# A change to a kernel

A Trainium2 kernel in Tile for eight cores. Each change is traced through the code before it is run; then its result is given, and at the end why.

## The inputs

From the reference program:

~~~python
D_MODEL = 1024
BATCH = 1
SEQ = 512
DEPTH = 1
HEAD_DIM = 64
N_META = 16
BLOCK_Q = 128
PAD = BLOCK_Q - N_META
SEG_BLOCKS = 8
SUB = 64
RWKV_HEADS = 6
SB_HEADS = 5
FOX_HEADS = 5
RWKV_W = RWKV_HEADS * HEAD_DIM
SB_W = SB_HEADS * HEAD_DIM
FOX_W = FOX_HEADS * HEAD_DIM
DECAY_RANK = 64
ICLR_RANK = 64
N_BRANCH = 3
SHIFT_W = 3 * RWKV_W + DECAY_RANK + ICLR_RANK
REST_W = 3 * SB_W + 3 * FOX_W + FOX_HEADS + N_BRANCH * D_MODEL
D_IN = SHIFT_W + REST_W
N_GROUPS = 4
EXPERTS_PER_GROUP = 4
N_EXPERTS = N_GROUPS * EXPERTS_PER_GROUP
TOP_K = 2
D_EXPERT = 256
NORM_EPS = 1e-6
RWKV_LN_EPS = 64e-5
NEG_INF = -1e30
kernel_name = "hybrid_rwkv7_stickbreak_fox_hiermoe"
~~~

The reference program's inputs, by name, type and shape, before any split over the cores:

~~~text
x: bfloat16 [1, 512, 1024]
meta_tokens: bfloat16 [16, 1024]
norm1_g: bfloat16 [1, 1024]
w_in: bfloat16 [1, 1024, 6277]
rwkv_mu: bfloat16 [1, 1280]
rwkv_w_up: bfloat16 [1, 64, 384]
rwkv_w0: bfloat16 [1, 384]
rwkv_a_up: bfloat16 [1, 64, 384]
rwkv_a0: bfloat16 [1, 384]
rwkv_k_k: bfloat16 [1, 6, 64]
rwkv_k_a: bfloat16 [1, 6, 64]
rwkv_r_k: bfloat16 [1, 6, 64]
rwkv_ln_g: bfloat16 [1, 384]
rwkv_ln_b: bfloat16 [1, 384]
fox_f_b: bfloat16 [1, 5]
fox_q_g: bfloat16 [1, 64]
fox_k_g: bfloat16 [1, 64]
w_p_rwkv: bfloat16 [1, 384, 1024]
w_p_sb: bfloat16 [1, 320, 1024]
w_p_fox: bfloat16 [1, 320, 1024]
w_out: bfloat16 [1, 1024, 1024]
norm2_g: bfloat16 [1, 1024]
moe_wg: bfloat16 [1, 1024, 4]
moe_bg: bfloat16 [1, 4]
moe_we: bfloat16 [1, 1024, 16]
moe_be: bfloat16 [1, 16]
moe_w_gate: bfloat16 [1, 16, 1024, 256]
moe_w_up: bfloat16 [1, 16, 1024, 256]
moe_w_down: bfloat16 [1, 16, 256, 1024]
~~~

## The kernel

This version passes the check below. Parts that the changes do not touch are left out, as marked.

~~~python
import numpy as np
import ml_dtypes
import concourse.bass as bass
from concourse import mybir
ALU = mybir.AluOpType
ACT = mybir.ActivationFunctionType
AXL = mybir.AxisListType
BF = mybir.dt.bfloat16
F16 = mybir.dt.float16
F32 = mybir.dt.float32
F32R = mybir.dt.float32r
MESH = ("core_a", "core_b", "hbm")
# ... lines 13 to 44 left out
def kernel(tc, ins, outs):
    nc = tc.nc
    V, S, PE, GP, SY = nc.vector, nc.scalar, nc.tensor, nc.gpsimd, nc.sync
    def dump(name, ap):
        if DBG:
            d = nc.dram_tensor("dbg_" + name, list(ap.shape), ap.dtype)
            nc.sync.dma_start(out=d[:], in_=ap)
    pid = nc.partition_id()
    W = ins["w_in"]
# ... lines 54 to 56 left out
    with tc.sbuf_pool(name="keep", bufs=1) as keep, tc.psum_pool(name="psum", bufs=1) as psum:
        def P1(shape, dt=F32, bufs=4):
            return psum.tile(shape, dt, name="p1", tag="p1", bufs=bufs)
        def table(i):
            ins_ = S.add_instruction(mybir.InstLoadActFuncSet(
                act_func_set_id=i, name=nc.get_next_instruction_name(), engine=mybir.EngineType.Activation))
            return ins_
        def P2(shape, dt=F32):
            return psum.tile(shape, dt, name="p2", tag="p2", bufs=2)
        cb = keep.tile([128, cnp.shape[1]], BF, name="cb")
# ... lines 67 to 72 stand in the diff
        x2 = ins["x"][0]
        for j in range(5):
            t = keep.tile([128, 1024], BF, name=f"xs{j}")
            xs.append(t)
        prow = keep.tile([16, 128], BF, name="prow")
        SY.dma_start(out=cb[:, 0:n_id], in_=cdram[:, 0:n_id])
        GP.dma_start(out=prow[0:8, :], in_=ins["norm1_g"][0].rearrange("(k p) -> k p", p=128))
        S.dma_start(out=xs[0][0:16, :], in_=ins["meta_tokens"][:, :])
        SY.dma_start(out=xs[0][16:128, :], in_=x2[0:112, :])
        S.dma_start(out=xs[1][:], in_=x2[112:240, :])
        SY.dma_start(out=xs[2][:], in_=x2[240:368, :])
        SY.dma_start(out=xs[3][:], in_=x2[368:496, :])
        SY.dma_start(out=xs[4][0:16, :], in_=x2[496:512, :])
        GP.dma_start(out=prow[8:16, :], in_=ins["norm2_g"][0].rearrange("(k p) -> k p", p=128))
        ident = C("ident")
        id32 = keep.tile([128, 128], F32, name="id32")
        blkr = keep.tile([128, 128], F32R, name="blkr")
        idh = keep.tile([128, 128], F16, name="idh")
        epsb = keep.tile([128, 2], F32, name="epsb")
        ss = keep.tile([128, 5], F32, name="ss")
        onesf = keep.tile([128, 2], F32, name="onesf")
        onesb = keep.tile([64, 1], BF, name="onesb")
        GP.memset(onesf[:], 1.0)
        GP.memset(onesb[:], 1.0)
        GP.memset(ss[:], 1.0)
        GP.memset(epsb[:, 0:1], EPS)
# ... lines 99 to 138 stand in the diff
            SY.dma_start(out=wp[64:128, 3:8], in_=ins["w_p_fox"][0].rearrange("(r p) c -> p r c", p=64))
            SY.dma_start(out=wout[:], in_=ins["w_out"][0].rearrange("(k p) c -> p k c", p=128))
            SY.dma_start(out=wr[:, :, 0:4], in_=ins["moe_wg"][0].rearrange("(k p) c -> p k c", p=128))
# ... lines 142 to 152 stand in the diff
        def tk(ap):
            return ap.rearrange("p (s f) -> p s f", f=64)
        def proj(wt):
            ps = P2([128, 2, 512])
            for h in range(2):
                for k in range(8):
                    PE.matmul(ps[:, h, 0:264], lhsT=wt[:, k, :], rhs=xT[:, k, 264 * h:264 * h + 264],
                              start=(k == 0), stop=(k == 7))
            return ps
        def gates():
            for b in range(3):
                ps = P1([128, 512])
                for k in range(8):
                    PE.matmul(ps[:], lhsT=wgt[:, b, k, :], rhs=xT[:, k, 16:528], start=(k == 0), stop=(k == 7))
                S.copy(pay[:, :, 64 + 64 * b:128 + 64 * b], tk(ps[:]))
        def rwkv_arm(pool):
# ... lines 169 to 198 stand in the diff
            smask = T([128, 9, 64], F32, "smask")
            GP.memset(smask[:], 1.0)
            GP.memset(smask[:, :, 0:1], 0.0)
            def half(t, a=0):
# ... lines 203 to 217 stand in the diff
            tc.keep_in_program_order(table(2))
            S.activation(wa2[0:64, :], uw[0:64, 48:576], ACT.Tanh)
            V.tensor_copy(wa2[64:128, :], uw[64:128, 48:576])
            uk = shifted("k", 1, wk)
            sq = pool.tile([128, 528], F32R, name="sq", tag="qa")
            S.activation(sq[:], uk[:, 48:576], ACT.Square, scale=pc[:, 6:7])
            psw = P2([128, 2, 512])
            for h in range(2):
                PE.matmul(psw[:, h, 0:264], lhsT=wup[0:64, :], rhs=wa2[0:64, 264 * h:264 * h + 264], start=True, stop=True)
            psa = P2([128, 2, 512])
            for h in range(2):
                PE.matmul(psa[:, h, 0:264], lhsT=wup[64:128, :], rhs=wa2[64:128, 264 * h:264 * h + 264], start=True, stop=True)
            ld = T([128, 576], F32, "ld")
            sa = T([128, 576], F32, "sa")
            GP.memset(ld[:, 0:48], 0.0)
            GP.memset(sa[:, 0:48], 0.0)
            S.activation(half(ld, 48), psw[:, :, 0:264], ACT.Sigmoid, bias=pc[:, 4:5])
            S.activation(half(sa, 48), psa[:, :, 0:264], ACT.Sigmoid, bias=pc[:, 5:6])
            L = T([128, 576], F32, "L")
            V.tensor_tensor_scan(L[:], data0=smask[:].rearrange("p a b -> p (a b)"), data1=ld[:], initial=0.0, op0=ALU.mult, op1=ALU.add)
            E = T([128, 9, 65], F32, "E")
            Gi = T([128, 9, 64], F32, "Gi")
            GP.memset(E[:, :, 0:1], 1.0)
            cst = float(np.exp(-0.5))
            tc.keep_in_program_order(table(6))
            S.activation(E[:, :, 1:65], c3(L), ACT.Exp, scale=-cst)
            S.activation(Gi[:], c3(L), ACT.Exp, scale=cst)
            psn = P2([128, 2, 512])
            for h in range(2):
                PE.matmul(psn[:, h, 0:264], lhsT=blkr[:], rhs=sq[:, 264 * h:264 * h + 264], start=True, stop=True)
            nrm = pool.tile([128, 528], F32, name="nrm", tag="qb")
            V.tensor_scalar(half(nrm), psn[:, :, 0:264], 1e-24, None, op0=ALU.max)
            S.activation(nrm[:], nrm[:], ACT.Ln)
            S.activation(nrm[:], nrm[:], ACT.Exp, scale=-0.5)
            kk = T([128, 576], F32, "kk")
            GP.memset(kk[:, 0:48], 0.0)
            V.scalar_tensor_tensor(kk[:, 48:576], in0=uk[:, 48:576], scalar=pc[:, 6:7], in1=nrm[:], op0=ALU.mult, op1=ALU.mult)
# ... lines 255 to 261 stand in the diff
            V.tensor_tensor(bkt[:, :, 0, :], in0=c3(bv), in1=Gi[:], op=ALU.mult)
            S.copy(bkt[64:128, :, 2, :], bkt[64:128, :, 0, :].bitcast(F32))
            kp = T([128, 576], F32, "kp")
            V.tensor_scalar(kp[:], sa[:], pc[:, 7:8], pd[:, 4:5], op0=ALU.mult, op1=ALU.add)
            V.tensor_tensor(kp[:], in0=kp[:], in1=uk[:], op=ALU.mult)
            V.tensor_tensor(bkt[:, :, 1, :], in0=c3(kp), in1=Gi[:], op=ALU.mult)
            ur = shifted("r", 0, wrr)
            GP.tensor_tensor(art[:, :, 1, :], in0=c3(ur), in1=E[:, :, 1:65], op=ALU.mult)
            rk = T([128, 512], F32R, "rk")
# ... lines 271 to 294 stand in the diff
                for h in range(2):
                    pg = P1([128, 3, 128])
# ... lines 297 to 310 stand in the diff
            for h in range(2):
                GP.tensor_copy(Q0[H[h]], GA[H[h], :, h, 0:64])
# ... lines 313 to 359 stand in the diff
                    c1 = min(c0 + 3, g1)
                    n = c1 - c0
                    pw = P1([128, 3, 128])
                    for c in range(c0, c1):
                        for h in range(2):
                            PE.matmul(pw[H[h], c - c0, :], lhsT=TTc[g][H[h], c - g0, :], rhs=X[H[h], c, :], start=True, stop=True)
                    S.copy(Wt[:, c0:c1, :], pw[:, 0:n, 0:64])
                    for h in range(2):
                        V.tensor_copy(UV[H[h], c0:c1, H[h]], pw[H[h], 0:n, 64:128])
# ... lines 369 to 372 left out
            for c0, c1 in G5:
                n = c1 - c0
                pm = P1([128, 5, 64])
# ... lines 376 to 388 stand in the diff
                    S.copy(SS[:, 1, :], pS[:])
                else:
                    PE.matmul(pS[:], lhsT=MT[:, c, :], rhs=SS[:, c, :], start=False, stop=True)
                    V.scalar_tensor_tensor(SS[:, c + 1, :], in0=SS[:, c, :].bitcast(F32), scalar=E[:, c, 64:65], in1=pS[:], op0=ALU.mult, op1=ALU.add)
            Y = T([128, 512], F32R, "Y")
            Yf = Y[:].bitcast(F32)
            ysq = T([128, 512], F32R, "ysq")
            mean = T([128, 512], F32, "mean")
# ... lines 397 to 408 stand in the diff
                pmu = P1([128, 2, 256])
                PE.matmul(pmu[:, 0], lhsT=blkr[:], rhs=Y[:, u], start=True, stop=True)
                PE.matmul(pmu[:, 1], lhsT=blkr[:], rhs=rk[:, u], start=True, stop=True)
                pe2 = P1([128, 256])
                PE.matmul(pe2[:], lhsT=blkr[:], rhs=ysq[:, u], start=True, stop=True)
                S.activation(msq[:, u], pmu[:, 0], ACT.Square, scale=1.0 / 64)
                V.scalar_tensor_tensor(mean[:, u], in0=pmu[:, 0], scalar=-1.0 / 64, in1=Yf[:, u], op0=ALU.mult, op1=ALU.add)
# ... lines 416 to 435 stand in the diff
            GP.dma_start(out=pr[1:2, 64:128], in_=ins["fox_k_g"][:, :])
# ... lines 437 to 443 stand in the diff
            V.tensor_copy(pc[:], pp[:, 0:2])
            V.tensor_scalar(pc[:, 0:1], pc[:, 0:1], 0.125, None, op0=ALU.mult)
            hi = slice(64, 128)
# ... lines 447 to 452 stand in the diff
            nq = T([128, 512], F32, "nq")
            def half(t, rows):
                return t[rows, :].rearrange("p (a b) -> p a b", a=2)
            al = slice(0, 128)
            ps = proj(wkk)
            S.activation(half(sqk, al), ps[:, :, 0:264], ACT.Square)
            V.tensor_copy(half(kT, lo), ps[lo, :, 0:264])
            psq = P1([128, 512])
            for k in range(8):
                PE.matmul(psq[:], lhsT=wq[:, k, :], rhs=xT[:, k, 16:528], start=(k == 0), stop=(k == 7))
            S.activation(sqq[:], psq[:], ACT.Square)
            V.tensor_scalar(qT[lo, :], psq[lo, :], 0.125, None, op0=ALU.mult)
            psn = P2([128, 2, 512])
            for h in range(2):
                PE.matmul(psn[:, h, 0:264], lhsT=blkr[:], rhs=sqk[:, 264 * h:264 * h + 264], start=True, stop=True)
            psm = P1([128, 512])
            PE.matmul(psm[:], lhsT=blkr[:], rhs=sqq[:], start=True, stop=True)
            S.activation(half(nk, hi), psn[hi, :, 0:264], ACT.Ln, scale=1.0 / 64, bias=epsb[hi, 0:1])
# ... lines 471 to 486 stand in the diff
            V.scalar_tensor_tensor(fa[:], in0=fl[:], scalar=-1.0, in1=fl[:], op0=ALU.mult, op1=ALU.min)
            S.activation(fa[:], fa[:], ACT.Exp)
            S.activation(fa[:], fa[:], ACT.Ln, bias=1.0)
            lf = T([128, 5], F32, "lf")
            V.scalar_tensor_tensor(lf[:], in0=fl[:], scalar=0.0, in1=fa[:], op0=ALU.min, op1=ALU.subtract)
            cum32 = T([128, 528], F32, "cum32")
            GP.tensor_copy(cum32[:], C("cum"))
            pcu = P2([128, 2, 512])
            for h in range(2):
                js = [j for j in range(5) if 128 * j < 264 * (h + 1)]
                for j in js:
                    nt = 128 if j < 4 else 16
                    a = max(128 * j, 264 * h)
                    PE.matmul(pcu[0:1, h, a - 264 * h:264], lhsT=lf[0:nt, j:j + 1],
                              rhs=cum32[0:nt, a - 128 * j:264 * (h + 1) - 128 * j], start=(j == 0), stop=(j == js[-1]))
            fkh = T([1, 2, 264], F16, "fkh")
            fkl = T([1, 2, 264], F16, "fkl")
            V.tensor_scalar(fkh[:], pcu[0:1, :, 0:264], -1.0, None, op0=ALU.mult)
            V.scalar_tensor_tensor(fkl[:], in0=pcu[0:1, :, 0:264], scalar=-1.0, in1=fkh[:], op0=ALU.mult, op1=ALU.subtract)
            fkhf = fkh[:].rearrange("p a b -> p (a b)")
# ... lines 507 to 513 stand in the diff
            smk = C("sbmask")
            def diag(j):
                if j == 0:
# ... lines 517 to 520 left out
            def sb_log(j):
                nt = 128 if j < 4 else 16
                q0 = q0s[j]
                z = P1([128, 512])
                PE.matmul(z[0:nt, q0:512], lhsT=kT[lo, 128 * j:128 * j + nt], rhs=qT[lo, q0:512], start=True, stop=True)
                az = pool.tile([128, 512], F32, name="az", tag="az", bufs=2)
                S.activation(az[0:nt, q0:], z[0:nt, q0:], ACT.Abs)
                S.activation(az[0:nt, q0:], az[0:nt, q0:], ACT.Exp, scale=-1.0)
                S.activation(az[0:nt, q0:], az[0:nt, q0:], ACT.Ln, bias=1.0)
                V.scalar_tensor_tensor(sp[0:nt, j, q0:], in0=z[0:nt, q0:], scalar=0.0, in1=az[0:nt, q0:], op0=ALU.max, op1=ALU.add)
                d0, d1, dm = diag(j)
                GP.tensor_tensor(sp[0:nt, j, d0:d1], in0=sp[0:nt, j, d0:d1], in1=dm, op=ALU.mult)
            def sb_weight(j):
                nt = 128 if j < 4 else 16
                q0 = q0s[j]
                z = P1([128, 512])
                PE.matmul(z[0:nt, q0:512], lhsT=kT[lo, 128 * j:128 * j + nt], rhs=qT[lo, q0:512], start=True, stop=False)
                PE.matmul(z[0:nt, q0:512], lhsT=C("trineg")[0:nt, 0:nt], rhs=sp[0:nt, j, q0:512], start=False, stop=(j == 4))
                for m in range(j + 1, 5):
                    nm_ = 128 if m < 4 else 16
                    PE.matmul(z[0:nt, q0s[m]:512], lhsT=C("neg1")[0:nm_, 0:nt], rhs=sp[0:nm_, m, q0s[m]:512], start=False, stop=(m == 4))
                S.activation(At[0:nt, j, q0:], z[0:nt, q0:], ACT.Exp)
                d0, d1, dm = diag(j)
                GP.tensor_tensor(At[0:nt, j, d0:d1], in0=At[0:nt, j, d0:d1], in1=dm, op=ALU.mult)
            pTs = T([128, 4, 5, 128], F16, "pTs")
            def fox(t):
                kl = 144 + 128 * t
# ... lines 548 to 554 stand in the diff
                    PE.matmul(s[:, m0:b], lhsT=ident, rhs=C("maskneg")[:, m0 - (kl - 128):b - (kl - 128)], start=False, stop=True)
                nm = pool.tile([128, 1], F32, name="nm", tag="nm", bufs=2)
                sm = pool.tile([128, 1], F32, name="sm", tag="sm", bufs=2)
                V.tensor_reduce(nm[:], s[:, 0:kl], axis=AXL.X, op=ALU.max, negate=True)
                p = pool.tile([128, 528], F16, name="p", tag="p", bufs=2)
                S.activation(p[:, 0:kl], s[:, 0:kl], ACT.Exp, bias=nm[:, 0:1], accum_out=sm[:, 0:1])
# ... lines 561 to 563 left out
                for j in range(t + 2):
                    nk_ = min(128, kl - 128 * j)
                    PE.transpose(ptp_[0:nk_, j, :], p[:, 128 * j:128 * j + nk_], idh[:])
# ... lines 567 to 573 left out
            for t in range(4):
                kl = 144 + 128 * t
                for j in range(t + 2):
                    nk_ = min(128, kl - 128 * j)
                    PE.matmul(yf[hi, 128 * t:128 * t + 128], lhsT=Vt[0:nk_, j, 64:128], rhs=pTs[0:nk_, t, j, :],
                              start=(j == 0), stop=(j == t + 1))
            V.tensor_copy(ymine(hi, 0, 512), tk(yf[hi, :]))
# ... lines 581 to 583 left out
            for j in range(5):
                nt = 128 if j < 4 else 16
# ... lines 586 to 597 stand in the diff
                return late.tile(shape, dt, name=name)
            def alltoall(dst, src, pat):
                with tc.collective(replica_groups=G8, shared_outs=[dst], sems=1) as cc:
# ... lines 601 to 609 stand in the diff
                PE.transpose(px[:, k, :], xown[:, 128 * k:128 * k + 128], ident[0:64, 0:64])
            V.tensor_copy(xoT[:], px[:])
            pg2 = P1([128, 16], BF)
            PE.transpose(pg2[:], prow[:], ident[0:16, 0:16])
            V.tensor_copy(gcol[:, 8:16], pg2[:, 8:16])
# ... lines 615 to 620 stand in the diff
            pa = P1([128, 8, 64]); pbb = P1([128, 8, 64]); pcc = P1([128, 8, 64])
            for d in range(8):
                ds_ = slice(128 * d, 128 * d + 128)
                for r in range(3):
                    PE.matmul(pa[:, d, :], lhsT=wp[:, r, ds_], rhs=mall[:, r, 0:64], start=(r == 0), stop=(r == 2))
# ... lines 626 to 632 left out
            V.scalar_tensor_tensor(m1[:], in0=gt[:, 0], scalar=1.0, in1=pa[:], op0=ALU.add, op1=ALU.mult)
            for q in (slice(0, 4), slice(4, 8)):
                V.scalar_tensor_tensor(m2[:, q], in0=gt[:, 1, q], scalar=1.0, in1=pbb[:, q], op0=ALU.add, op1=ALU.mult)
                V.scalar_tensor_tensor(m3[:, q], in0=gt[:, 2, q], scalar=1.0, in1=pcc[:, q], op0=ALU.add, op1=ALU.mult)
                GP.tensor_tensor(m1[:, q], in0=m1[:, q], in1=m2[:, q], op=ALU.add)
# ... lines 638 to 702 left out
            w1 = T([64, 1], F32, "w1"); w2 = T([64, 1], F32, "w2")
# ... lines 704 to 726 left out
            for e in range(2):
                es = slice(C_SLOT * e, C_SLOT * e + C_SLOT)
                pg = P1([128, 2, 256]); pu = P1([128, 2, 256])
# ... lines 730 to 737 left out
            for d in range(8):
                py = P1([128, 2, 256])
# ... lines 740 to 766 left out
~~~

## The check

Each version is built for the chip and then run in the instruction-level simulator with its race detector on. The run must end, and the outputs must be finite and agree with the reference within bounds. A version can fail by a data race, a semaphore race, a deadlock, NaN or inf, wrong values, a read of memory that it has not written, or a refusal by the build. The simulator fills memory that was never written with NaN and refuses most reads of bytes that still belong to an earlier tile. Tile gives a tile its slot at its first write; tiles of one tag take their slots in the order in which the code first writes them, while other ready work may be reordered; a deadlock over slots is found when the kernel is built.

## Change 1, to the kernel above

~~~diff
--- before.py
+++ after.py
@@ -67,6 +67,9 @@
         def C(k, rows=slice(0, 128)):
             a, b = coff[k]
             return cb[rows, a:b]
+        role = nc.snap((pid + 5) >> 3) if hasattr(nc, "snap") else (pid + 5) >> 3
+        by_engine = {e: role for e in (mybir.EngineType.PE, mybir.EngineType.Activation, mybir.EngineType.DVE, mybir.EngineType.Pool, mybir.EngineType.SP)}
+        arms = tc.switch_hint(by_engine, 2, "role")
         tc.keep_in_program_order(table(6))
         n_id = coff["ident"][1]
         xs = []
@@ -99,40 +102,40 @@
         GP.memset(epsb[:, 1:2], LN_EPS)
         V.tensor_copy(idh[:], ident)
         GP.tensor_copy(id32[:], ident)
-        xT = keep.tile([128, 8, 528], F16, name="xT")
+        xT = keep.tile([128, 8, 640], F32R, name="xT")
+        GP.memset(xT[:, :, 528:640].bitcast(F32), 0.0)
         rt = keep.tile([128, 5], F32, name="rt")
         gcol = keep.tile([128, 16], F32, name="gcol")
         sq_junk = keep.tile([128, 1024], BF, name="sq_junk")
+        dg = keep.tile([128, 5, 2, 128], F16, name="dg")
         for j in range(5):
             nt = 128 if j < 4 else 16
             S.activation(sq_junk[0:nt, :], xs[j][0:nt, :], ACT.Square, accum_out=ss[0:nt, j:j + 1])
             S.activation(rt[0:nt, j:j + 1], ss[0:nt, j:j + 1], ACT.Ln, bias=epsb[0:nt, 0:1], scale=1.0 / 1024)
             S.activation(rt[0:nt, j:j + 1], rt[0:nt, j:j + 1], ACT.Exp, scale=-0.5)
-            xn = xs[j][:].bitcast(F16)
-            V.tensor_scalar(xn[0:nt, :], xs[j][0:nt, :], rt[0:nt, j:j + 1], None, op0=ALU.mult)
+            V.tensor_scalar(dg[0:nt, j, 0, 0:nt], ident[0:nt, 0:nt], rt[0:nt, j:j + 1], None, op0=ALU.mult)
+            V.scalar_tensor_tensor(dg[0:nt, j, 1, 0:nt], in0=ident[0:nt, 0:nt], scalar=rt[0:nt, j:j + 1], in1=dg[0:nt, j, 0, 0:nt], op0=ALU.mult, op1=ALU.subtract)
             if j == 0:
                 ptp = P1([128, 16], BF)
                 PE.transpose(ptp[:, 0:8], prow[0:8, :], ident[0:8, 0:8])
                 V.tensor_copy(gcol[:, 0:8], ptp[:, 0:8])
-            pt = P1([128, 8, 128], F16)
+            pt = P2([128, 8, 128])
             for k in range(8):
-                PE.transpose(pt[:, k, 0:nt], xn[0:nt, 128 * k:128 * k + 128], idh[0:nt, 0:nt])
+                for i in range(2):
+                    PE.matmul(pt[:, k, 0:nt], lhsT=xs[j][0:nt, 128 * k:128 * k + 128], rhs=dg[0:nt, j, i, 0:nt], start=(i == 0), stop=(i == 1))
             V.tensor_tensor(xT[:, :, 128 * j:128 * j + nt], in0=pt[:, :, 0:nt],
                             in1=gcol[:, 0:8].unsqueeze(2).to_broadcast([128, 8, nt]), op=ALU.mult)
-        dump("xT", xT[:])
-        wgt = keep.tile([128, 3, 8, 128], BF, name="wgt")
+        dump("xT", xT[:, :, 0:528].bitcast(F32))
+        wgt = keep.tile([128, 3, 8, 128], F32R, name="wgt")
         wp = keep.tile([128, 8, 1024], BF, name="wp")
         wout = keep.tile([128, 8, 1024], BF, name="wout")
-        mg = keep.tile([128, 2, 8, 256], BF, name="mg")
-        mu = keep.tile([128, 2, 8, 256], BF, name="mu")
-        md = keep.tile([128, 2, 2, 1024], BF, name="md")
         wr = keep.tile([128, 8, 20], BF, name="wr")
         rbias = keep.tile([64, 20], BF, name="rbias")
         xown = keep.tile([64, 1024], BF, name="xown")
         def load_late():
             SY.dma_start(out=cb[:, n_id:], in_=cdram[:, n_id:])
             for b in range(3):
-                SY.dma_start(out=wgt[:, b], in_=W[0, :, bass.ds(pid * 128 + (3205 + 1024 * b), 128)].rearrange("(k p) c -> p k c", p=128))
+                GP.dma_start(out=wgt[:, b], in_=W[0, :, bass.ds(pid * 128 + (3205 + 1024 * b), 128)].rearrange("(k p) c -> p k c", p=128))
             SY.dma_start(out=xown[:], in_=x2[bass.ds(pid * 64, 64), :])
             SY.dma_start(out=wp[:, 0:3], in_=ins["w_p_rwkv"][0].rearrange("(r p) c -> p r c", p=128))
             SY.dma_start(out=wp[0:64, 3:8], in_=ins["w_p_sb"][0].rearrange("(r p) c -> p r c", p=64))
@@ -142,11 +145,6 @@
             SY.dma_start(out=wr[:, :, 4:20], in_=ins["moe_we"][0].rearrange("(k p) c -> p k c", p=128))
             SY.dma_start(out=rbias[:, 0:4], in_=ins["moe_bg"][0].partition_broadcast(64))
             SY.dma_start(out=rbias[:, 4:20], in_=ins["moe_be"][0].partition_broadcast(64))
-            for e in range(2):
-                SY.dma_start(out=mg[:, e], in_=ins["moe_w_gate"][0, bass.ds(pid * 2 + e, 1)].rearrange("o (k p) c -> p (o k) c", p=128))
-                SY.dma_start(out=mu[:, e], in_=ins["moe_w_up"][0, bass.ds(pid * 2 + e, 1)].rearrange("o (k p) c -> p (o k) c", p=128))
-            for e in range(2):
-                SY.dma_start(out=md[:, e], in_=ins["moe_w_down"][0, bass.ds(pid * 2 + e, 1)].rearrange("o (k p) c -> p (o k) c", p=128))
         pay = keep.tile([128, 8, 256], F16, name="pay")
         def ymine(rows, a, b):
             return pay[rows, a // 64:b // 64, 0:64]
@@ -169,30 +167,31 @@
             def T(shape, dt, name):
                 return pool.tile(shape, dt, name=name)
             rp = nc.s_assert_within(pid, 0, 2, skip_runtime_bounds_check_because="this arm runs on cores 0 to 2 only")
-            wk = T([128, 8, 128], BF, "wk"); wa = T([128, 8, 128], BF, "wa")
-            wrr = T([128, 8, 128], BF, "wrr"); wv = T([128, 8, 128], BF, "wv")
+            wk = T([128, 8, 128], F32R, "wk"); wa = T([128, 8, 128], F32R, "wa")
+            wrr = T([128, 8, 128], F32R, "wrr"); wv = T([128, 8, 128], F32R, "wv")
             for w_, off, dyn in ((wa, 1152, 0), (wk, 384, 1), (wrr, 0, 1), (wv, 768, 1)):
                 src = W[0, :, bass.ds(rp * 128 + off, 128)] if dyn else W[0, :, off:off + 128]
-                SY.dma_start(out=w_[:], in_=src.rearrange("(k p) c -> p k c", p=128))
-            pr = T([16, 128], BF, "pr")
+                GP.dma_start(out=w_[:], in_=src.rearrange("(k p) c -> p k c", p=128))
+            pr = T([128, 16], BF, "pr")
             wup = T([128, 128], BF, "wup")
-            GP.memset(pr[:], 0.0)
             mu_ = ins["rwkv_mu"]
-            GP.dma_start(out=pr[0:3, :], in_=mu_[0, 0:1152].rearrange("(a c) -> a c", a=3)[:, bass.ds(rp * 128, 128)])
-            GP.dma_start(out=pr[3:4, :], in_=mu_[:, 1152:1280])
-            rows = [ins[nm][:, bass.ds(rp * 128, 128)] for nm in ("rwkv_w0", "rwkv_a0")]
-            rows += [ins[nm].rearrange("o h d -> o (h d)")[:, bass.ds(rp * 128, 128)] for nm in ("rwkv_k_k", "rwkv_k_a", "rwkv_r_k")]
-            rows += [ins[nm][:, bass.ds(rp * 128, 128)] for nm in ("rwkv_ln_g", "rwkv_ln_b")]
+            hsl = bass.ds(rp * 128, 128)
+            for i in range(3):
+                SY.dma_start(out=pr[:, i:i + 1], in_=mu_[:, bass.ds(rp * 128 + 384 * i, 128)].rearrange("o p -> p o"))
+            SY.dma_start(out=pr[:, 3:4], in_=mu_[:, 1152:1280].rearrange("o p -> p o"))
+            SY.dma_start(out=wup[0:64, :], in_=ins["rwkv_w_up"][0][:, hsl])
+            SY.dma_start(out=wup[64:128, :], in_=ins["rwkv_a_up"][0][:, hsl])
+            rows = [ins[nm][:, hsl] for nm in ("rwkv_w0", "rwkv_a0")]
+            rows += [ins[nm].rearrange("o h d -> o (h d)")[:, hsl] for nm in ("rwkv_k_k", "rwkv_k_a", "rwkv_r_k")]
+            rows += [ins[nm][:, hsl] for nm in ("rwkv_ln_g", "rwkv_ln_b")]
             for i, r in enumerate(rows):
-                (GP if i % 2 else SY).dma_start(out=pr[4 + i:5 + i, :], in_=r)
-            GP.dma_start(out=wup[0:64, :], in_=ins["rwkv_w_up"][0][:, bass.ds(rp * 128, 128)])
-            GP.dma_start(out=wup[64:128, :], in_=ins["rwkv_a_up"][0][:, bass.ds(rp * 128, 128)])
+                SY.dma_start(out=pr[:, 4 + i:5 + i], in_=r.rearrange("o p -> p o"))
             load_late()
-            GP.tensor_copy(blkr[:], C("blk"))
-            pp = P1([128, 16], BF)
-            PE.transpose(pp[:], pr[:], ident[0:16, 0:16])
-            pc = T([128, 16], F32, "pc")
-            V.tensor_copy(pc[:], pp[:])
+            idr = T([128, 128], F32R, "idr")
+            V.tensor_copy(idr[:], ident)
+            V.tensor_copy(blkr[:], C("blk"))
+            pc = T([128, 11], F32, "pc")
+            V.tensor_copy(pc[:], pr[:, 0:11])
             pd = T([128, 8], F32, "pd")
             V.tensor_scalar(pd[:, 0:4], pc[:, 0:4], -1.0, 1.0, op0=ALU.mult, op1=ALU.add)
             V.tensor_scalar(pd[:, 4:5], pc[:, 7:8], -1.0, 1.0, op0=ALU.mult, op1=ALU.add)
@@ -203,15 +202,17 @@
                 return t[:, a:a + 528].rearrange("p (a b) -> p a b", a=2)
             def c3(t):
                 return t[:].rearrange("p (c t) -> p c t", t=64)
-            def shifted(nm, i, wt):
+            def shifted(nm, i, wt, dt=F32, width=576, lead=48):
                 ps = proj(wt)
                 tmp = pool.tile([128, 529], F32, name="tmp", tag="tmp", bufs=2)
-                us = T([128, 576], F32, "us_" + nm)
+                us = T([128, width], dt, "us_" + nm)
                 GP.memset(tmp[:, 0:1], 0.0)
-                GP.memset(us[:, 0:48], 0.0)
+                GP.memset(us[:, 0:lead].bitcast(F32), 0.0)
+                if width > lead + 528:
+                    GP.memset(us[:, lead + 528:].bitcast(F32), 0.0)
                 S.activation(half(tmp, 1), ps[:, :, 0:264], ACT.Copy, scale=pc[:, i:i + 1])
-                V.scalar_tensor_tensor(half(us, 48), in0=ps[:, :, 0:264], scalar=pd[:, i:i + 1], in1=half(tmp), op0=ALU.mult, op1=ALU.add)
-                dump("us_" + nm, us[:])
+                V.scalar_tensor_tensor(half(us, lead), in0=ps[:, :, 0:264], scalar=pd[:, i:i + 1], in1=half(tmp), op0=ALU.mult, op1=ALU.add)
+                dump("us_" + nm, us[:].bitcast(F32))
                 return us
             uw = shifted("wa", 3, wa)
             wa2 = T([128, 528], F16, "wa2")
@@ -255,7 +256,8 @@
             dump("L", L[:]); dump("kk", kk[:]); dump("sa", sa[:])
             art = T([128, 9, 2, 64], F32R, "art")
             bkt = T([128, 9, 3, 64], F32R, "bkt")
-            bkh = T([128, 9, 2, 64], F16, "bkh")
+            bkh = T([128, 9, 3, 64], F32R, "bkh")
+            a16 = T([128, 9, 64], F16, "a16")
             V.scalar_tensor_tensor(art[:, :, 0, :], in0=c3(kk), scalar=-1.0, in1=E[:, :, 0:64], op0=ALU.mult, op1=ALU.mult)
             bv = pool.tile([128, 576], F32, name="bv", tag="qc")
             V.tensor_tensor(bv[:], in0=sa[:], in1=kk[:], op=ALU.mult)
@@ -271,24 +273,21 @@
             rk0 = pool.tile([128, 512], F32, name="rk0", tag="qa")
             GP.tensor_scalar(rk0[:], ur[:, 64:576], pc[:, 8:9], None, op0=ALU.mult)
             GP.tensor_tensor(rk[:], in0=rk0[:], in1=kp[:, 64:576], op=ALU.mult)
-            uv = shifted("v", 2, wv)
-            v16 = T([128, 576], F16, "v16")
-            S.copy(v16[:], uv[:])
+            uv = shifted("v", 2, wv, F32R, 704, 112)
+            gates()
+            S.copy(a16[:], art[:, :, 0, :].bitcast(F32))
             for i in range(2):
                 V.tensor_tensor(bkh[:, :, i, :], in0=bkt[:, :, i, :].bitcast(F32), in1=E[:, :, 64:65].to_broadcast([128, 9, 64]), op=ALU.mult)
+            S.copy(bkh[:, :, 2, :], bkh[:, :, 0, :].bitcast(F32))
             H = (slice(0, 64), slice(64, 128))
-            UV = T([128, 9, 128], F16, "UV")
-            BK = T([128, 9, 128], F16, "BK")
+            UV = T([128, 9, 128], F32R, "UV")
+            BK = T([128, 9, 128], F32R, "BK")
+            BKb = T([128, 9, 64], F16, "BKb")
             G5 = ((0, 5), (5, 9))
-            for c0, c1 in G5:
-                pv = P1([128, 8, 128], F16)
-                for c in range(c0, c1):
-                    for h in range(2):
-                        PE.transpose(pv[H[1 - h], c - c0, H[h]], v16[H[h], 64 * c:64 * c + 64], idh[H[h], H[h]])
-                for h in range(2):
-                    S.copy(UV[H[1 - h], c0:c1, H[h]], pv[H[1 - h], 0:c1 - c0, H[h]])
-            GA = T([128, 9, 2, 128], F16, "GA")
             groups = ((0, 3), (3, 6), (6, 9))
+            GA = T([128, 9, 2, 64], F16, "GA")
+            GR = T([128, 9, 2, 64], F32R, "GR")
+            GRb = T([128, 9, 64], F16, "GRb")
             gm = C("gamask")
             for c0, c1 in groups:
                 n = c1 - c0
@@ -297,14 +296,20 @@
                     for c in range(c0, c1):
                         PE.matmul(pg[:, c - c0, :], lhsT=bkt[H[h], c, h:h + 2, :].rearrange("p b t -> p (b t)"),
                                   rhs=art[H[h], c].rearrange("p b t -> p (b t)"), start=True, stop=True)
-                    V.tensor_tensor(GA[:, c0:c1, h, :], in0=pg[:], in1=gm.unsqueeze(1).to_broadcast([128, n, 128]), op=ALU.mult)
-            for c0, c1 in G5:
-                for h in range(2):
-                    pv = P1([128, 5, 64], F16)
-                    for c in range(c0, c1):
-                        for i in range(2):
-                            PE.transpose(pv[H[i ^ h], c - c0, :], bkh[H[h], c, i, :], idh[H[h], H[h]])
-                    S.copy(BK[:, c0:c1, H[h]], pv[:, 0:c1 - c0, :])
+                    V.tensor_tensor(GA[:, c0:c1, h, :], in0=pg[:, :, 0:64], in1=gm[:, 0:64].unsqueeze(1).to_broadcast([128, n, 64]), op=ALU.mult)
+                    V.tensor_tensor(GR[:, c0:c1, h, :], in0=pg[:, :, 64:128], in1=gm[:, 64:128].unsqueeze(1).to_broadcast([128, n, 64]), op=ALU.mult)
+                    GP.tensor_copy(GRb[H[h], c0:c1], GR[H[h], c0:c1, h, :].bitcast(F32))
+            VA = T([128, 9, 64], F16, "VA")
+            for w0, w1 in ((-1, 3), (3, 7), (7, 9)):
+                pv = P1([128, 4, 128])
+                for w in range(w0, w1):
+                    PE.matmul(pv[:, w - w0, :], lhsT=uv[:, 64 * (w + 1):64 * (w + 1) + 128], rhs=idr[:], start=True, stop=True)
+                a0, a1 = max(w0, 0), w1
+                S.copy(UV[0:64, a0:a1, 64:128], pv[0:64, a0 - w0:a1 - w0, 64:128])
+                b0, b1 = w0 + 1, min(w1 + 1, 9)
+                S.copy(UV[64:128, b0:b1, 0:64], pv[64:128, b0 - 1 - w0:b1 - 1 - w0, 0:64])
+            for h in range(2):
+                GP.tensor_copy(VA[H[1 - h]], UV[H[1 - h], :, H[h]].bitcast(F32))
             P0 = T([128, 9, 64], F16, "P0")
             Q0 = T([128, 9, 64], F16, "Q0")
             TT = T([128, 9, 64], F16, "TT")
@@ -313,47 +318,63 @@
             ppz = P1([128, 9, 64], F16)
             for c in range(9):
                 for h in range(2):
-                    PE.transpose(ppz[H[h], c, :], GA[H[h], c, h, 0:64], idh[H[h], H[h]])
+                    PE.transpose(ppz[H[h], c, :], GA[H[h], c, h, :], idh[H[h], H[h]])
             S.copy(P0[:], ppz[:])
             for h in range(2):
                 V.tensor_tensor(TT[H[h]], in0=GA[H[h], :, h, 0:64], in1=idh[H[h], H[h]].unsqueeze(1).to_broadcast([64, 9, 64]), op=ALU.add)
             X = T([128, 9, 128], F16, "X")
-            for c0, c1 in G5:
-                n = c1 - c0
-                pa = P1([128, 5, 64])
-                pz = P1([128, 5, 64])
-                for c in range(c0, c1):
+            def make_x():
+                pa = P1([128, 9, 64], F16)
+                for c in range(9):
                     for h in range(2):
-                        PE.transpose(pa[H[h], c - c0, :], art[H[h], c, 0, :].bitcast(F32), id32[H[h], H[h]])
-                        PE.matmul(pz[H[h], c - c0, :], lhsT=GA[H[1 - h], c, h, 0:64], rhs=UV[H[1 - h], c, H[h]], start=True, stop=True)
-                S.copy(X[:, c0:c1, 0:64], pa[:, 0:n])
-                S.copy(X[:, c0:c1, 64:128], pz[:, 0:n])
+                        PE.transpose(pa[H[h], c, :], a16[H[h], c, :], idh[H[h], H[h]])
+                S.copy(X[:, :, 0:64], pa[:])
+                for c0, c1 in G5:
+                    n = c1 - c0
+                    pz = P1([128, 5, 64])
+                    for c in range(c0, c1):
+                        for h in range(2):
+                            PE.matmul(pz[H[h], c - c0, :], lhsT=GA[H[1 - h], c, h, :], rhs=VA[H[1 - h], c, :], start=True, stop=True)
+                    S.copy(X[:, c0:c1, 64:128], pz[:, 0:n])
+            def make_bk():
+                for c0, c1 in ((0, 4), (4, 8), (8, 9)):
+                    pv = P1([128, 4, 128])
+                    for c in range(c0, c1):
+                        for h in range(2):
+                            PE.matmul(pv[:, c - c0, H[h]], lhsT=bkh[:, c, h:h + 2, :].rearrange("p b t -> p (b t)"), rhs=idr[:, H[h]], start=True, stop=True)
+                    S.copy(BK[:, c0:c1, :], pv[:, 0:c1 - c0, :])
+                for h in range(2):
+                    GP.tensor_copy(BKb[H[h]], BK[H[h], :, H[h]].bitcast(F32))
             Pc = [P0[:, c0:c1] for c0, c1 in G5]
             Qc = [Q0[:, c0:c1] for c0, c1 in G5]
             TTc = [TT[:, c0:c1] for c0, c1 in G5]
+            def mm(n, L_, R_):
+                ps = P1([128, 5, 64])
+                for c in range(n):
+                    for h in range(2):
+                        PE.matmul(ps[H[h], c, :], lhsT=L_[H[h], c, :], rhs=R_[H[h], c, :], start=True, stop=True)
+                return ps[:, 0:n]
             for l in range(1, 6):
                 for g, (c0, c1) in enumerate(G5):
                     n = c1 - c0
-                    def mm(ps, L_, R_):
-                        for c in range(n):
-                            for h in range(2):
-                                PE.matmul(ps[H[h], c, :], lhsT=L_[H[h], c, :], rhs=R_[H[h], c, :], start=True, stop=True)
                     Pn = pool.tile([128, 5, 64], F16, name="Pn", tag=f"Pn{g}", bufs=2)
-                    pp_ = P1([128, 5, 64])
-                    mm(pp_, Qc[g], Pc[g])
-                    S.copy(Pn[:, 0:n], pp_[:, 0:n])
+                    pp_ = mm(n, Qc[g], Pc[g])
+                    S.copy(Pn[:, 0:n], pp_)
                     if l < 5:
                         Qn = pool.tile([128, 5, 64], F16, name="Qn", tag=f"Qn{g}", bufs=2)
-                        pq = P1([128, 5, 64])
-                        mm(pq, Pc[g], Qc[g])
-                        (V.tensor_copy if g else S.copy)(Qn[:, 0:n], pq[:, 0:n])
+                        pq = mm(n, Pc[g], Qc[g])
+                        (V.tensor_copy if g else S.copy)(Qn[:, 0:n], pq)
                         Qc[g] = Qn[:, 0:n]
+                    Pc[g] = Pn[:, 0:n]
+                for g, (c0, c1) in enumerate(G5):
+                    n = c1 - c0
                     TTn = pool.tile([128, 5, 64], F16, name="TTn", tag=f"TTn{g}", bufs=2)
-                    ptt = P1([128, 5, 64])
-                    mm(ptt, Pn[:, 0:n], TTc[g])
-                    V.tensor_tensor(TTn[:, 0:n], in0=ptt[:, 0:n], in1=TTc[g], op=ALU.add)
+                    V.tensor_tensor(TTn[:, 0:n], in0=mm(n, Pc[g], TTc[g]), in1=TTc[g], op=ALU.add)
                     TTc[g] = TTn[:, 0:n]
-                    Pc[g] = Pn[:, 0:n]
+                if l == 1:
+                    make_x()
+                if l == 2:
+                    make_bk()
             Wt = T([128, 9, 64], F16, "Wt")
             for g, (g0, g1) in enumerate(G5):
                 for c0 in range(g0, g1, 3):
@@ -376,13 +397,13 @@
                 pq = P1([128, 5, 64])
                 for c in range(c0, c1):
                     for h in range(2):
-                        PE.matmul(pm[H[h], c - c0, :], lhsT=Wt[H[h], c, :], rhs=BK[H[h], c, H[h]], start=True, stop=True)
-                        PE.matmul(pq[H[h], c - c0, :], lhsT=Wt[H[h], c, :], rhs=GA[H[h], c, h, 64:128], start=True, stop=True)
+                        PE.matmul(pm[H[h], c - c0, :], lhsT=Wt[H[h], c, :], rhs=BKb[H[h], c, :], start=True, stop=True)
+                        PE.matmul(pq[H[h], c - c0, :], lhsT=Wt[H[h], c, :], rhs=GRb[H[h], c, :], start=True, stop=True)
                 for h in range(2):
                     S.copy(MT[H[h], c0:c1, H[h]], pm[H[h], 0:n])
                     V.tensor_tensor(QT[H[h], c0:c1, H[h]], in0=pq[H[h], 0:n], in1=art[H[h], c0:c1, 1, :].bitcast(F32), op=ALU.add)
             SS = T([128, 9, 128], F32R, "SS")
-            for c in range(8):
+            def scan(c):
                 pS = P1([128, 128])
                 PE.matmul(pS[:], lhsT=BK[:, c, :], rhs=UV[:, c, :], start=True, stop=(c == 0))
                 if c == 0:
@@ -397,12 +418,12 @@
             msq = T([128, 512], F32, "msq")
             var = T([128, 512], F32, "var")
             bo = T([128, 512], F32, "bo")
-            for c0, c1 in ((1, 5), (5, 9)):
+            def finish_y(c0, c1):
                 u = slice(64 * (c0 - 1), 64 * (c1 - 1))
                 py = P1([128, 4, 128])
                 for c in range(c0, c1):
                     PE.matmul(py[:, c - c0, :], lhsT=SS[:, c, :], rhs=QT[:, c, :], start=True, stop=False)
-                    PE.matmul(py[:, c - c0, :].rearrange("p (h t) -> p h t", h=2), lhsT=UV[:, c, :], rhs=GA[:, c, :, 64:128], start=False, stop=True)
+                    PE.matmul(py[:, c - c0, :].rearrange("p (h t) -> p h t", h=2), lhsT=UV[:, c, :], rhs=GR[:, c], start=False, stop=True)
                 for h in range(2):
                     S.copy(tk(Y[H[h], u]), py[H[h], :, H[h]])
                 S.activation(ysq[:, u], Yf[:, u], ACT.Square)
@@ -416,20 +437,26 @@
                 V.scalar_tensor_tensor(var[:, u], in0=pe2[:], scalar=1.0 / 64, in1=msq[:, u], op0=ALU.mult, op1=ALU.subtract)
                 S.activation(var[:, u], var[:, u], ACT.Ln, bias=epsb[:, 1:2])
                 S.activation(var[:, u], var[:, u], ACT.Exp, scale=-0.5)
-                V.tensor_tensor(bo[:, u], in0=pmu[:, 1], in1=uv[:, 64 * c0:64 * c1], op=ALU.mult)
+                V.tensor_tensor(bo[:, u], in0=pmu[:, 1], in1=uv[:, 64 * c0 + 64:64 * c1 + 64].bitcast(F32), op=ALU.mult)
                 V.scalar_tensor_tensor(mean[:, u], in0=mean[:, u], scalar=pc[:, 9:10], in1=var[:, u], op0=ALU.mult, op1=ALU.mult)
                 V.scalar_tensor_tensor(ymine(slice(0, 128), u.start, u.stop), in0=tk(mean[:, u]), scalar=pc[:, 10:11], in1=tk(bo[:, u]), op0=ALU.add, op1=ALU.add)
-            gates()
+            for c in range(5):
+                scan(c)
+            finish_y(1, 5)
+            for c in range(5, 8):
+                scan(c)
+            finish_y(5, 9)
         def attn_arm(pool):
             def T(shape, dt, name):
                 return pool.tile(shape, dt, name=name)
             ap_ = nc.s_assert_within(pid, 3, 7, skip_runtime_bounds_check_because="this arm runs on cores 3 to 7 only")
-            wq = T([128, 8, 128], BF, "wq"); wkk = T([128, 8, 128], BF, "wkk"); wvv = T([128, 8, 129], BF, "wvv")
+            wq = T([128, 8, 128], F32R, "wq"); wkk = T([128, 8, 128], F32R, "wkk"); wvv = T([128, 8, 130], F32R, "wvv")
+            GP.memset(wvv[:, :, 129:130].bitcast(F32), 0.0)
             base = ap_ * 64 - 192
             for w_, o_ in ((wkk, 320), (wq, 0), (wvv, 640)):
-                SY.dma_start(out=w_[:, :, 0:64], in_=W[0, :, bass.ds(base + (1280 + o_), 64)].rearrange("(k p) c -> p k c", p=128))
-                SY.dma_start(out=w_[:, :, 64:128], in_=W[0, :, bass.ds(base + (2240 + o_), 64)].rearrange("(k p) c -> p k c", p=128))
-            SY.dma_start(out=wvv[:, :, 128:129], in_=W[0, :, bass.ds(ap_ + (3200 - 3), 1)].rearrange("(k p) c -> p k c", p=128))
+                GP.dma_start(out=w_[:, :, 0:64], in_=W[0, :, bass.ds(base + (1280 + o_), 64)].rearrange("(k p) c -> p k c", p=128))
+                GP.dma_start(out=w_[:, :, 64:128], in_=W[0, :, bass.ds(base + (2240 + o_), 64)].rearrange("(k p) c -> p k c", p=128))
+            GP.dma_start(out=wvv[:, :, 128:129], in_=W[0, :, bass.ds(ap_ + (3200 - 3), 1)].rearrange("(k p) c -> p k c", p=128))
             pr = T([16, 128], BF, "pr")
             GP.memset(pr[:], 1.0)
             GP.dma_start(out=pr[0:1, 64:128], in_=ins["fox_q_g"][:, :])
@@ -437,7 +464,7 @@
             fbt = T([128, 1], BF, "fbt")
             GP.dma_start(out=fbt[:], in_=ins["fox_f_b"][0, bass.ds(ap_ - 3, 1)].partition_broadcast(128))
             load_late()
-            GP.tensor_copy(blkr[:], C("blk"))
+            V.tensor_copy(blkr[:], C("blk"))
             pp = P1([128, 16], BF)
             PE.transpose(pp[:], pr[:], ident[0:16, 0:16])
             pc = T([128, 2], F32, "pc")
@@ -447,6 +474,8 @@
             lo = slice(0, 64)
             kT = T([128, 528], F16, "kT")
             qT = T([128, 512], F16, "qT")
+            kf = T([128, 528], F32R, "kf")
+            qf = T([128, 512], F32R, "qf")
             sqk = T([128, 528], F32R, "sqk")
             sqq = T([128, 512], F32R, "sqq")
             nk = T([128, 528], F32, "nk")
@@ -471,16 +500,16 @@
             S.activation(nk[hi, :], nk[hi, :], ACT.Exp, scale=-0.5)
             S.activation(nq[hi, :], psm[hi, :], ACT.Ln, scale=1.0 / 64, bias=epsb[hi, 0:1])
             S.activation(nq[hi, :], nq[hi, :], ACT.Exp, scale=-0.5)
-            V.scalar_tensor_tensor(half(kT, hi), in0=ps[hi, :, 0:264], scalar=pc[hi, 1:2], in1=half(nk, hi), op0=ALU.mult, op1=ALU.mult)
-            V.scalar_tensor_tensor(qT[hi, :], in0=psq[hi, :], scalar=pc[hi, 0:1], in1=nq[hi, :], op0=ALU.mult, op1=ALU.mult)
+            V.scalar_tensor_tensor(half(kf, hi), in0=ps[hi, :, 0:264], scalar=pc[hi, 1:2], in1=half(nk, hi), op0=ALU.mult, op1=ALU.mult)
+            V.scalar_tensor_tensor(qf[hi, :], in0=psq[hi, :], scalar=pc[hi, 0:1], in1=nq[hi, :], op0=ALU.mult, op1=ALU.mult)
             Vt = T([128, 5, 128], F16, "Vt")
             fl = T([128, 5], F32, "fl")
             GP.memset(fl[:], 0.0)
             for j in range(5):
                 nt = 128 if j < 4 else 16
-                pv = P1([128, 129])
+                pv = P1([128, 130])
                 for k in range(8):
-                    PE.matmul(pv[0:nt, :], lhsT=xT[:, k, 128 * j:128 * j + nt], rhs=wvv[:, k, :], start=(k == 0), stop=(k == 7))
+                    PE.matmul(pv[:], lhsT=xT[:, k, 128 * j:128 * j + 128], rhs=wvv[:, k, :], start=(k == 0), stop=(k == 7))
                 V.tensor_copy(Vt[0:nt, j, :], pv[0:nt, 0:128])
                 V.tensor_tensor(fl[0:nt, j:j + 1], in0=pv[0:nt, 128:129], in1=fbt[0:nt, :], op=ALU.add)
             fa = T([128, 5], F32, "fa")
@@ -507,7 +536,7 @@
             fklf = fkl[:].rearrange("p a b -> p (a b)")
             onesh = T([1, 128], F16, "onesh")
             GP.memset(onesh[:], 1.0)
-            dump("kT", kT[:])
+            pass
             sp = T([128, 5, 512], F16, "sp")
             At = T([128, 5, 512], F16, "At")
             q0s = [0, 112, 240, 368, 496]
@@ -548,7 +577,7 @@
                 s = P2([128, 1024])
                 segs = [(0, min(kl, 512))] + ([(512, kl)] if kl > 512 else [])
                 for a, b in segs:
-                    PE.matmul(s[:, a:b], lhsT=qT[hi, 128 * t:128 * t + 128], rhs=kT[hi, a:b], start=True, stop=False)
+                    PE.matmul(s[:, a:b], lhsT=qf[hi, 128 * t:128 * t + 128], rhs=kf[hi, a:b], start=True, stop=False)
                     PE.matmul(s[:, a:b], lhsT=onesh[:], rhs=fkhf[:, a:b], start=False, stop=False)
                     PE.matmul(s[:, a:b], lhsT=onesh[:], rhs=fklf[:, a:b], start=False, stop=False)
                     m0 = max(a, kl - 128)
@@ -586,12 +615,13 @@
                 PE.matmul(yb[lo, q0s[j]:512], lhsT=Vt[0:nt, j, 0:64], rhs=At[0:nt, j, q0s[j]:512], start=(j == 0), stop=(j == 4))
             V.tensor_copy(ymine(lo, 0, 512), tk(yb[lo, :]))
             gates()
-        with tc.If(pid > 2) as cmp:
-            with tc.sbuf_pool(name="arm_a", bufs=1) as pool:
-                attn_arm(pool)
-        with cmp.Else():
-            with tc.sbuf_pool(name="arm_r", bufs=1) as pool:
-                rwkv_arm(pool)
+        for arm in tc.Switch(role, 2, arms):
+            if arm == 0:
+                with tc.sbuf_pool(name="arm_r", bufs=1) as pool:
+                    rwkv_arm(pool)
+            else:
+                with tc.sbuf_pool(name="arm_a", bufs=1) as pool:
+                    attn_arm(pool)
         dump("pay", pay[:])
         with tc.sbuf_pool(name="late", bufs=1) as late:
             def T(shape, dt, name):
@@ -601,9 +631,16 @@
                     (recv,) = cc.sems
                     inc = cc.remote_dma_broadcast_einops(dst, src, remote_sem=recv, rearrange=pat)
                     cc.wait_inc(recv, inc, acquire=[dst])
+            mg = late.tile([128, 2, 8, 256], BF, name="mg")
+            mu = late.tile([128, 2, 8, 256], BF, name="mu")
+            md = late.tile([128, 2, 2, 1024], BF, name="md")
             mall = T([128, 8, 256], F16, "mall")
             alltoall(mall[:], pay[:], "R p S f -> S p R f")
-            tc.keep_in_program_order(table(18))
+            for e in range(2):
+                SY.dma_start(out=mg[:, e], in_=ins["moe_w_gate"][0, bass.ds(pid * 2 + e, 1)].rearrange("o (k p) c -> p (o k) c", p=128))
+                SY.dma_start(out=mu[:, e], in_=ins["moe_w_up"][0, bass.ds(pid * 2 + e, 1)].rearrange("o (k p) c -> p (o k) c", p=128))
+            for e in range(2):
+                SY.dma_start(out=md[:, e], in_=ins["moe_w_down"][0, bass.ds(pid * 2 + e, 1)].rearrange("o (k p) c -> p (o k) c", p=128))
             xoT = T([128, 8, 64], F32, "xoT")
             px = P1([128, 8, 64], BF)
             for k in range(8):
@@ -615,6 +652,8 @@
             wr32 = T([128, 8, 20], F32, "wr32")
             V.tensor_copy(wr32[:], wr[:])
             gt = T([128, 3, 8, 64], F32, "gt")
+            S.copy(gt[:, 0, 0, 0:1], epsb[:, 0:1])
+            tc.keep_in_program_order(table(18))
             for b in range(3):
                 S.activation(gt[:, b], mall[:, :, 64 + 64 * b:128 + 64 * b], ACT.Tanh, scale=0.5)
             tc.keep_in_program_order(table(6))
~~~

### Trace

1. Hunks in order.
 - Role: `role`, `by_engine` and `tc.switch_hint` are added.
 - Front: `xT` goes from F16 [128,8,528] to F32R [128,8,640]; `dg` is added; transposes become two matmuls into a P2 tile; `wgt` becomes F32R; `mg`, `mu`, `md` leave `keep`.
 - `load_late`: `wgt` loads move to GP and the expert loads leave.
 - RWKV setup: four F32R weights loaded by GP; `pr` becomes [128,16], filled by columns; `idr` is added.
 - `shifted`: dtype, width and lead become parameters.
 - RWKV body: `bkh`, `UV`, `BK` become F32R; `a16`, `BKb`, `GR`, `GRb`, `VA` are added; `v16` goes; `GA` is halved; `make_x`, `make_bk`, `scan`, `finish_y` are split out; `gates()` moves earlier.
 - Attention: F32R weights, `wvv` 130 wide, `kf` and `qf` added.
 - Arms: `tc.Switch` replaces `If`/`Else`.
 - Late: `mg`, `mu`, `md` and their loads; `table(18)` follows a dummy copy.

2. Role. `(pid + 5) >> 3` gives 5, 6, 7 → 0 for cores 0 to 2 and 8 to 12 → 1 for cores 3 to 7. `if arm == 0` runs `rwkv_arm`, which matches `s_assert_within(pid, 0, 2)`. The interior of `Switch` is not printed. The arm assignment closes.

3. Front PSUM. `pt = P2([128, 8, 128])` is 4096 B, two banks. P2 with two slots holds four banks and P1 with four holds four: eight. Does a later `start` spoil an earlier group in the bank? Each k runs i=0 (start) then i=1 (stop) before the next k, so earlier sums are complete; the Trainium skill's PSUM page says only bits are cleared, not data. For j=4, nt=16: operands are `xs[4][0:16]` and `dg[0:16,4,i,0:16]`, both written. BF against F16 are both 2-byte operands. The value is x times (hi + lo) of `rt`, the same norm. Closed.

4. `xT` readers. `proj` reads 0:528 and `gates` 16:528. The attention `pv` reads `128*j:128*j+128`; at j=4 that is 512:640. Columns 512:528 come from the loop, and 528:640 from `GP.memset(xT[:, :, 528:640].bitcast(F32), 0.0)`. `wvv` column 129 is zeroed, 128 loaded. No unwritten bytes.

5. Weight DMAs. F32R destinations cast, and the Trainium skill's DMA page ties casts to GpSimd. `wgt`, `wk`, `wa`, `wrr`, `wv`, `wq`, `wkk`, `wvv` all use `GP.dma_start`. `mg`, `mu`, `md` remain BF on SY. Closed.

6. `pr`. Columns 0..2, 3 and 4..10 are written (seven `rows`). `V.tensor_copy(pc[:], pr[:, 0:11])` reads exactly these. `pc[:, 10:11]` is the highest later use.

7. `UV`. `uv` has width 704, lead 112: zeros 0:112, data 112:640, zeros 640:704. For w=-1 the window starts at column 0, and its lower 64 output partitions (64:128) hold chunk 0. First trip (-1,3): `UV[0:64,0:3]` from pv 1:4, `UV[64:128,0:4]` from pv 0:4. Middle (3,7): 3:7 and 4:8. Last (7,9): 7:9 and 8:9; w=8 reads 576:704. Chunk 0..8 is complete in each half. `VA` takes those halves; the other diagonal blocks come from `pw`. Bonus reads `uv[:, 64*c0+64:...]`, the old offset plus 64, correct for the new lead.

8. `BK`. For h=0 slots 0,1 put b on partitions 0:64 and k on 64:128; for h=1 slots 1,2 put k on 0:64 and b on 64:128, as the removed `H[i ^ h]` did. Slot 2 is filled by the added `S.copy`. `BKb[H[h]]` picks the b blocks. `make_bk` runs at l=2, before `pm`.

9. `GA`/`GR`. Columns 0:64 go to `GA`, 64:128 to `GR`. `GRb` feeds `pq` as F16 with `Wt` F16; `GR[:, c]` is F32R beside `UV` F32R. `scan(0..4)` writes `SS` up to 5 before `finish_y(1, 5)` reads 1..4; scans 5..7 write 6..8 before the last. In the doubling, `Pc[g]` is set before the `TTn` loop; two slots per tag suffice, because the product at l needs only l-1. Every P1 tile is drained by its own copy or add. Closed.

10. Attention. `kT[hi]` and `qT[hi]` lose their writers; the printed hi readers moved to `kf[hi]`, `qf[hi]`, both written by the two `scalar_tensor_tensor` lines. `sb_log` reads lo only. Closed.

11. Space: does `keep` plus the RWKV arm fit in a partition? `keep` after, in bytes: `xs` 10240; `prow`, `id32`, `blkr`, `idh` 1536; small columns 122; `xT` 8·640·4 = 20480; `sq_junk` 2048; `dg` 2560; `wgt` 12288; `wp`, `wout` 32768; `wr`, `rbias` 360; `xown` 2048; `pay` 4096. Sum 88546, without `cb`. `cb` holds at least `ident`, `blk`, `gamask`, `cum` of 528 columns and other masks, upwards of 2 KB.

12. RWKV arm after: four weights 16384; `pr`, `wup`, `pc`, `pd`, `idr` 876; `smask` 2304; `tmp` 4232; `us` 3·2304+2816 = 9728; `wa2` 1056; `qa`, `qb`, `qc` 6528; `ld`, `sa`, `L` 6912; `E` 2340; `Gi`, `kk`, `kp` 6912; `art` 4608; `bkt`, `bkh` 13824; `a16` 1152; `rk` 2048; `UV`, `BK` 9216; `BKb`, `VA`, `GRb` 3456; `GA` 2304; `GR` 4608; `P0`, `Q0`, `TT` 3456; `X` 2304; `Pn`, `Qn`, `TTn` 7680; `Wt` 1152; `SS` 4608; six Y-stage tiles 12288. Sum 129976. `MT` and `QT` are allocated in left-out lines; at [128,9,128] in four bytes they add 9216, giving 139192.

13. Total: 88546 + 129976 = 218522 before `MT`, `QT` and `cb`; 227738 with the two. The Trainium skill's SBUF page gives 224 KiB active and about 208 KiB usable. The excess is about 5,700 B without the hidden tiles and about 14,900 B with them, `cb` still to add. Does the same count fit the passing code? Its `keep` is 92386 and its arm 115244 with `MT`, `QT`: 207630 plus `cb`, under about 212,800. The count therefore agrees with the passing version, and net growth is -3840 + 23948 = 20108 B, far above the at most about 5,200 B that remained.

14. Could tiles share? `T` gives each tile its own name and so its own tag; sharing appears only where `tag="qa"`, `"qb"`, `"qc"` are written, already counted. `mg`, `mu`, `md` moved to `late`, which helps only after the arm closes. `keep` stays open throughout. Whether the builder recovers dead slots across tags is not shown. The attention arm is much smaller.

15. Late. The dummy `S.copy` into `gt[:, 0, 0, 0:1]` is overwritten by Tanh on the same tile, an ordinary tracked write-after-write. The expert loads finish before their tracked readers.

16. Weighing. Data flow, PSUM and operand types close everywhere traced. The one fault is allocation: the RWKV arm with four-byte weights and intermediates beside the larger `xT` and `wgt` exceeds the usable partition. It would be met at build, on every schedule. The forecast is a refusal for lack of space; the residual doubt is the hidden tiles and the allocator's reuse.

Verdict before the run: the build refuses it (chance of passing: 36 in 100).

### Result

The version was refused by the build.

~~~text
ValueError: Not enough space for pool "arm_r" with 136.03125 kb per partition, max_allocated=0 in MemoryType.SB. There was 117.46875 kb per partition left
Pool allocated at kernel.py:692
~~~

## Trying a fix

Steps 11 to 13 found it: `arm_r` asks for 136.03125 kb, their 139192 B plus padding, and 117.46875 kb remain beside `keep`. The gap is 19008 B. `wp` and `wout` hold 32768 B of `keep` and are printed in use only after the arms, so `late` can own them.

~~~diff
--- before.py
+++ after.py
@@ -128,6 +128,4 @@
         dump("xT", xT[:, :, 0:528].bitcast(F32))
         wgt = keep.tile([128, 3, 8, 128], F32R, name="wgt")
-        wp = keep.tile([128, 8, 1024], BF, name="wp")
-        wout = keep.tile([128, 8, 1024], BF, name="wout")
         wr = keep.tile([128, 8, 20], BF, name="wr")
         rbias = keep.tile([64, 20], BF, name="rbias")
@@ -138,8 +136,4 @@
                 GP.dma_start(out=wgt[:, b], in_=W[0, :, bass.ds(pid * 128 + (3205 + 1024 * b), 128)].rearrange("(k p) c -> p k c", p=128))
             SY.dma_start(out=xown[:], in_=x2[bass.ds(pid * 64, 64), :])
-            SY.dma_start(out=wp[:, 0:3], in_=ins["w_p_rwkv"][0].rearrange("(r p) c -> p r c", p=128))
-            SY.dma_start(out=wp[0:64, 3:8], in_=ins["w_p_sb"][0].rearrange("(r p) c -> p r c", p=64))
-            SY.dma_start(out=wp[64:128, 3:8], in_=ins["w_p_fox"][0].rearrange("(r p) c -> p r c", p=64))
-            SY.dma_start(out=wout[:], in_=ins["w_out"][0].rearrange("(k p) c -> p k c", p=128))
             SY.dma_start(out=wr[:, :, 0:4], in_=ins["moe_wg"][0].rearrange("(k p) c -> p k c", p=128))
             SY.dma_start(out=wr[:, :, 4:20], in_=ins["moe_we"][0].rearrange("(k p) c -> p k c", p=128))
@@ -635,6 +629,12 @@
             mu = late.tile([128, 2, 8, 256], BF, name="mu")
             md = late.tile([128, 2, 2, 1024], BF, name="md")
+            wp = late.tile([128, 8, 1024], BF, name="wp")
+            wout = late.tile([128, 8, 1024], BF, name="wout")
             mall = T([128, 8, 256], F16, "mall")
             alltoall(mall[:], pay[:], "R p S f -> S p R f")
+            SY.dma_start(out=wp[:, 0:3], in_=ins["w_p_rwkv"][0].rearrange("(r p) c -> p r c", p=128))
+            SY.dma_start(out=wp[0:64, 3:8], in_=ins["w_p_sb"][0].rearrange("(r p) c -> p r c", p=64))
+            SY.dma_start(out=wp[64:128, 3:8], in_=ins["w_p_fox"][0].rearrange("(r p) c -> p r c", p=64))
+            SY.dma_start(out=wout[:], in_=ins["w_out"][0].rearrange("(k p) c -> p k c", p=128))
             for e in range(2):
                 SY.dma_start(out=mg[:, e], in_=ins["moe_w_gate"][0, bass.ds(pid * 2 + e, 1)].rearrange("o (k p) c -> p (o k) c", p=128))
~~~

The space beside `keep` grows to 120288 + 32768 = 153056 B, and `arm_r` needs 139296 B, so 13760 B stay free. The `late` pool takes the same 32768 B that `keep` gives up, so the total there is unchanged by the patch; its left-out tiles are not counted. The moved loads are tracked like those of `mg`. The main doubt is a fault in code that the build had not yet reached. Chance of passing: 73 in 100.

The patched version passed the check.

The run confirms that freeing 32768 B closes the shortage; the patched version was not run on a chip. The patch cures the fault and keeps the wider types. The `wp` and `wout` loads give up their place beside the arms. "printed in use only after the arms" holds for `wp`; for `wout` only its tile and its load are printed, so its later use was a guess, as are `MT` and `QT` in 139192.

## Why change 1 failed

The rule comes from the build's message and from the size in it, which equals the sum over the tags: an SBUF pool opened inside another SBUF pool must fit in what the open pool leaves, and, without `offset=`, slots of different tags are added up whether or not their tiles are still in use.

Before the change, two-byte weights and intermediates kept the arm small enough beside `keep`, although `keep` then also held `mg`, `mu` and `md`. Most of what their move released went to the wider `xT` and `wgt` and to `dg`.

On a chip. The build refuses this version, so no program exists and nothing reaches a chip.

The trace in hindsight. Steps 11 to 13 decided it. Rounding the slots of `tmp`, `pc` and `E` up to a multiple of 32 bytes adds 56 + 20 + 28 = 104 to their 139192, which gives the arm's reported size; the four-byte `MT` and `QT`, taken from left-out lines, fit that figure.
Step 9: "the product at l needs only l-1" is false for `TTn`: `mm(n, Pc[g], TTc[g])` reads the `Pn` of level l. Two slots still hold levels l and l-1. Its "Every P1 tile is drained by its own copy or add" is also too wide: `pg` is drained by two `ALU.mult` lines.
Step 14: "sharing appears only where" `qa`, `qb`, `qc` is false: `tag="tmp"` and the `Pn`, `Qn`, `TTn` tags share too, and step 12 had counted them. Its "which helps only after the arm closes" is false as well: moving `mg`, `mu` and `md` out of `keep` frees 24576 bytes while the arm is open, and the patched version moves `wp` and `wout` for the same kind of gain. The result settles step 14's doubt: dead slots of different tags were not reclaimed.

To carry over. When a change widens or adds tiles in an SBUF pool nested inside an open SBUF pool, or in the open pool itself, add up both pools per partition with 32-byte padding, counting, without `offset=`, for each distinct tag its `bufs` slots at the size of its largest tile. Then compare the growth with the room that the passing version left.
